# A change to a kernel

A Trainium2 kernel in Tile. Each change is traced through the code before it is run; then its result is given, and at the end why.

## The inputs

From the reference program:

~~~python
D_MODEL = 1024
BATCH = 1
SEQ = 256
DEPTH = 2
CHUNK = 64
Q_BLOCK = 128
N_MEM = 256
EPS = 1e-6
NEG_INF = -1e30
ROPE_THETA = 500000.0
RET_THETA = 10000.0
RET_HEADS = 4
RET_DK = 64
RET_DV = 128
MLA_HEADS = 8
MLA_Q_RANK = 256
MLA_KV_RANK = 128
MLA_NOPE = 64
MLA_ROPE = 32
MLA_DV = 64
DIFF_HEADS = 4
DIFF_HD = 64
DIFF_ROT = DIFF_HD // 4
N_BRANCH = 3
BRANCH_WIDTH = 512
CROSS_HEADS = 4
CROSS_HD = D_MODEL // CROSS_HEADS
D_FF = 2816
IN_SPLITS = (
    RET_HEADS * RET_DK,
    RET_HEADS * RET_DK,
    RET_HEADS * RET_DV,
    RET_HEADS * RET_DV,
    MLA_Q_RANK,
    MLA_KV_RANK + MLA_ROPE,
    2 * DIFF_HEADS * DIFF_HD,
    2 * DIFF_HEADS * DIFF_HD,
    2 * DIFF_HEADS * DIFF_HD,
    N_BRANCH * D_MODEL,
)
IN_WIDTH = sum(IN_SPLITS)
D_MIX = D_MODEL
SB_HEAD_DIM = 64
SB_HEADS = (D_MIX // 2) // SB_HEAD_DIM
SB_WIDTH = SB_HEADS * SB_HEAD_DIM
SB_BLOCK = 128
GLA_HEADS = 4
GLA_DV = (D_MIX // 2) // GLA_HEADS
GLA_DK = GLA_DV // 2
GLA_RANK = 16
N_GROUPS = 4
def setup_inputs(seed=0):
    out = dict(first_inputs(seed))
    for name, value in second_inputs(seed + 1).items():
        if name != "x":
            out[name + "_2"] = value
    return out
def setup_inputs(seed=0):
    import zlib
    import numpy as np
    out = dict(_drawn_inputs(seed))
    spreads = {}
    factors = {'mla_q_norm': 6.889,
     'mla_kv_norm': 3.339,
     'b_ada_2': 3.95,
     'norm_mix_2': 8.0,
     'norm_ffn_2': 8.0,
     'b_gk_2': 8.0,
     'q_gain_2': 8.0,
     'k_gain_2': 8.0,
     'gla_gain_2': 8.0,
     'b_router_grp_2': 8.0,
     'b_router_exp_2': 8.0}
    for name, (base, spread) in spreads.items():
        noise = np.random.default_rng([zlib.crc32(name.encode()), seed]).standard_normal(out[name].shape)
        drawn = base * np.exp(spread * noise) if base else spread * noise
        out[name] = __import__('jax').numpy.asarray(drawn.astype(out[name].dtype))
    for name, factor in factors.items():
        out[name] = (out[name] * factor).astype(out[name].dtype)
    return out
~~~

## The kernel

This version passes the check below. Parts that the changes do not touch are left out, as marked.

~~~python
import math
from collections import deque
from contextlib import ExitStack, nullcontext
import numpy as np
import concourse.bacc as bacc
import concourse.bass as bass
import concourse.tile as tile
from concourse import mybir
F32 = mybir.dt.float32
F32R = mybir.dt.float32r
BF16 = mybir.dt.bfloat16
I32 = mybir.dt.int32
# ... lines 13 to 27 left out
HALVES = tuple(d // 2 for d, _ in ROPE_SETS)
NROPE = sum(HALVES)
HALF = (slice(0, 512), slice(512, 1024))
CAP = 32
SPLITS = 8
RAWS = ["raw%d" % i for i in range(4)]
PAIRS = ["pair%d" % i for i in range(2)]
RAWS2, SPLITS2 = RAWS[:3], SPLITS - 2 * len(PAIRS)
EXTRA2 = RAWS[3:] + PAIRS
ADA_UP, ADA_K, ADA_DOWN = range(1, 9), (2, 3, 4, 5), (0, 4, 9, 13)
MIX2 = ("win2", "wlr", "w_out2")
ORDERED = {mybir.EngineType.PE, mybir.EngineType.Activation, mybir.EngineType.DVE, mybir.EngineType.Pool}
# ... lines 40 to 73 left out
    same = (i[:, None] // CHUNK) == (i[None, :] // CHUNK)
# ... lines 75 to 144 left out
class Stream:
    def __init__(self, kern, keys, limit=None):
        self.kern, self.keys = kern, list(keys)
        self.raws, self.ready = [], deque()
        self.free, self.tags = deque(RAWS), []
        self.slots, self.used, self.pair = deque(["hl"] * SPLITS2 + PAIRS), deque(), None
# ... lines 151 to 154 left out
    def load(self, limit=None):
        while len(self.raws) < len(self.keys) and len(self.raws) != limit:
            name, index, _ = self.keys[len(self.raws)]
# ... lines 158 to 163 left out
    def slot(self, i):
# ... lines 165 to 168 left out
        name, index, _ = self.keys[i]
        few = name in MIX2 and (name != "win2" or index[1] > 1)
        tag = next((t for t in self.slots if not few or t == "hl"), None)
        if tag is None:
            return None
        self.slots.remove(tag)
# ... lines 175 to 177 left out
        tile = self.kern.rawp.tile([128, 2048], F32R, tag=tag, name="pair")
# ... lines 179 to 181 left out
    def pump(self, n=SPLITS):
        while n and self.emitted < len(self.items):
            i, c0, w = self.items[self.emitted]
            if i >= len(self.raws):
                return
            place = self.slot(i)
            if place is None:
                return
            last = self.emitted + 1 == len(self.items) or self.items[self.emitted + 1][0] != i
            self.ready.append((i, self.kern.split(place, self.raws[i], c0, w, self.keys[i][2] and self.emitted % 2)))
            self.emitted += 1
            if last:
                self.taken(i)
            n -= 1
    def take(self, name, index):
        self.pump()
# ... lines 198 to 200 left out
    def release(self):
        tag = self.used.popleft()
        if tag:
            self.slots.append(tag)
    def raw(self, name, index):
# ... lines 206 to 210 left out
class Kernel:
# ... lines 212 to 215 left out
    def pool(self, name, bufs=1, **kw):
        return self.ctx.enter_context(self.tc.tile_pool(name=name, bufs=bufs, **kw))
# ... lines 218 to 223 left out
    def load(self, ap, tag, cut=False):
        raw = self.rawp.tile([128, 2048], F32, tag=tag, name="raw")
        if ap.shape[0] == 256:
            self.nc.sync.dma_start(raw.rearrange("p (b n) -> p b n", b=2), ap.rearrange("(b p) n -> p b n", b=2))
            return raw
        n = ap.shape[-1]
        for c in (slice(0, n // 2), slice(n // 2, n)) if cut else (slice(0, n),):
            self.nc.sync.dma_start(raw[:, c], ap[:, c])
        return raw
    def split(self, place, raw, c0, n, pool=False):
        nc = self.nc
        hi, lo = place[:, :n], place[:, 512:512 + n]
        nc.scalar.activation(hi, raw[:, c0:c0 + n], AF.Copy)
        eng = nc.gpsimd if pool else nc.vector
        eng.tensor_tensor(out=lo, in0=raw[:, c0:c0 + n], in1=hi.bitcast(F32), op=ALU.subtract)
        return hi, lo
    def hilo(self, hi, lo, src):
        self.nc.scalar.activation(hi, src, AF.Copy)
        self.nc.vector.tensor_sub(lo, src, hi.bitcast(F32))
    def mm3(self, out, x, w, start, stop):
        (xh, xl), (wh, wl) = x, w
        te = self.nc.tensor
        te.matmul(out, xh, wh, start=start, stop=False)
        te.matmul(out, xh, wl, start=False, stop=False)
        te.matmul(out, xl, wh, start=False, stop=stop)
# ... lines 249 to 266 left out
    def need(self, flag):
        for _ in range(1000):
# ... lines 269 to 274 left out
    def drain(self):
        for _ in range(1000):
# ... lines 277 to 282 left out
    def dense(self, keys, kt, n, lhs, outs, mid=None):
        total = len(keys) * kt
        for i, key in enumerate(keys):
            for s in range(kt):
                k = i * kt + s
                w = self.st.take(*key)
                for t in range(2):
                    self.mm3(outs[t][:, :n], lhs(k, t), w, k == 0, k == total - 1)
                self.st.release()
# ... lines 292 to 294 left out
    def staggered(self, keys, lhs):
        outs = self.mm("first")
        parts = []
        te = self.nc.tensor
        def run(t):
            for k0 in (0, 4):
                if t == 0:
                    parts.extend(self.st.take(*keys[k0 // 4]) for _ in range(4))
# ... lines 303 to 305 left out
                for k in range(k0, k0 + 4):
                    te.matmul(outs[t], lhs(k, t)[1], parts[k][0], start=False, stop=(k == 7))
                    if t == 1:
                        self.st.release()
                        self.st.pump(1)
        return outs, run
    def dense_out(self, keys, lhs, tail, closing=None, mid=(), ada=None):
        ys = [self.mm("y%d" % t) for t in range(2)]
# ... lines 314 to 316 left out
        for k, c in items[:head]:
            xs = [lhs(k, t) for t in range(2)]
            w = self.st.take(*keys[k // 2])
            for t in range(2):
                self.mm3(ys[t][c], xs[t], w, k == 0, k == total - 1)
            self.st.release()
# ... lines 323 to 325 left out
        xs = {(k, t): lhs(k, t) for k, _ in items[head:] for t in range(2)}
# ... lines 327 to 329 left out
        parts = [(k, c, self.st.take(*keys[k // 2])) for k, c in items[head:]]
        for c in range(2):
            for k, cc, w in parts:
                if cc == c:
                    self.mm3(ys[0][c], xs[k, 0], w, k == 0, k == total - 1)
        def rest(n, pump=0):
            for k, c, w in parts[:n]:
                self.mm3(ys[1][c], xs[k, 1], w, k == 0, k == total - 1)
                self.st.release()
            del parts[:n]
            self.st.pump(pump)
        return ys, rest
# ... lines 342 to 350 left out
        g = self.gainp.tile([128, 1024], F32, tag="gain", name="gain")
# ... lines 352 to 356 left out
    def to_fm_g(self, src, dst, nk):
        for k0 in range(0, nk, 4):
# ... lines 359 to 364 left out
            self.hilo(dst[0][:, k0:k0 + w, :], dst[1][:, k0:k0 + w, :], v)
            yield 0.5
    def to_fm(self, src, dst, nk):
        for _ in self.to_fm_g(src, dst, nk):
            pass
# ... lines 370 to 379 left out
    def A1(self, name):
        return self.A(name).rearrange("p a b -> p (a b)")
    def post_load(self, post):
        if post is None:
            return None
        if post[0] == "norm":
            return self.gain(post[1])
        return self.mod(*post[1:])
# ... lines 388 to 394 left out
    def add_post(self, y, t, post, g, u, junk):
        nc, x = self.nc, self.x[t]
        if post[0] == "gate":
            for i, c in enumerate(HALF):
                nc.vector.tensor_mul(u[:, c], y[i], g[:, c])
            yield
            for i, c in enumerate(HALF):
                nc.vector.tensor_add(x[:, c], x[:, c], u[:, c])
            yield
            return
        ms = self.small.tile([128, 2], F32, tag="ms", name="ms")
        rs = self.small.tile([128, 1], F32, tag="r", name="rs")
        f = 2.0 if post[2] else 1.0
        for i, c in enumerate(HALF):
            self.square_sum(ms[:, i:i + 1], y[i], D / f ** 2, junk[:, c])
            if i == 0:
                nc.vector.tensor_mul(u[:, c], y[i], g[:, c])
        self.rstd2(rs, ms, EPS * f ** 2)
        nc.vector.tensor_mul(u[:, HALF[1]], y[1], g[:, HALF[1]])
        yield
        for c in HALF:
            nc.vector.scalar_tensor_tensor(x[:, c], u[:, c], rs, x[:, c], op0=ALU.mult, op1=ALU.add)
        yield
    def pre_norm(self, x, g, sh, junk, h):
# ... lines 419 to 421 left out
        for i, c in enumerate(HALF):
# ... lines 423 to 426 left out
        if sh is not None:
            nc.vector.tensor_mul(h[:, HALF[1]], x[:, HALF[1]], g[:, HALF[1]])
        for c in HALF:
# ... lines 430 to 433 left out
    def boundary(self, ys, rest, post, gp, gn, first=None, filler=None):
        tiles = [(self.A1("u"), self.A1("h")) for t in range(2)]
        hT = self.new_h() if gn is not None else None
        posts = [self.add_post(ys[t], t, post, gp, *tiles[t]) if ys is not None else iter((0, 0)) for t in range(2)]
# ... lines 438 to 453 left out
        rest = rest or (lambda n, pump=0: None)
# ... lines 455 to 463 left out
        self.st.pump(2)
# ... lines 465 to 471 left out
    def finish(self, keys, lhs, post, pre, closing=None, mid=(), ada=None, tail=SPLITS, experts=False, **kw):
        gp = self.post_load(post)
# ... lines 474 to 476 left out
        ys, rest = self.dense_out(keys, lhs, tail, closing, mid, ada)
        if experts:
            return self.into_experts(ys, rest, gp, gn)
        return self.boundary(ys, rest, post, gp, gn, **kw)
    def setup(self):
        nc, a = self.nc, self.a
        self.queues, self.ready, self.clock, self.flags = (deque(), deque()), [0, 0], 0.0, set()
# ... lines 484 to 490 left out
        self.rawp = self.pool("raw")
# ... lines 492 to 496 left out
        for c in HALF:
# ... lines 498 to 502 left out
    def open_splits(self, keys, limit=None):
        self.hl_ctx = ExitStack()
        self.hlp = self.hl_ctx.enter_context(self.tc.tile_pool(name="hl", bufs=SPLITS - 2 * len(PAIRS), side="right"))
        if keys:
            self.st = Stream(self, keys, limit)
    def close_splits(self):
        self.hl_ctx.close()
    def setup_rope(self):
# ... lines 511 to 515 left out
        with self.tc.tile_pool(name="ropew", bufs=1) as wp:
            mrow = self.A1("mrow")[0:1, 0:256]
# ... lines 518 to 567 left out
    def ffn(self, l, which, hT, ps, pre, first):
# ... lines 569 to 571 left out
        with tc.tile_pool(name="ffn", bufs=1) as fp:
# ... lines 573 to 576 left out
            def act_T(j, act, ah, al):
# ... lines 578 to 582 left out
                self.hilo(ah, al, tp.rearrange("p (a b) -> p a b", a=2))
# ... lines 584 to 604 left out
    def rope(self, x, heads, si, rot, tmpp):
        nc = self.nc
        half = rot // 2
        o = sum(HALVES[:si])
        c = self.cos[:, :, o:o + half].unsqueeze(2).to_broadcast([128, 2, heads, half])
        s = self.sin[:, :, o:o + half].unsqueeze(2).to_broadcast([128, 2, heads, half])
        x1, x2 = x[:, :, :, 0:half], x[:, :, :, half:rot]
        t1, t2 = (tmpp.tile([128, 512], F32, tag="rt", name="rt")[:, :2 * heads * half].rearrange(
            "p (t h d) -> p t h d", t=2, h=heads) for _ in range(2))
# ... lines 614 to 637 left out
    def transposes(self, dst, blocks, rows=128):
        for _ in self.transposes_g(dst, blocks, rows):
            pass
# ... lines 641 to 645 left out
        te = self.nc.tensor
# ... lines 647 to 672 left out
        te = self.nc.tensor
# ... lines 674 to 697 left out
    def mix(self, l, hT, ps, pre):
# ... lines 699 to 704 left out
        with ExitStack() as es:
# ... lines 706 to 760 left out
            for half in range(2):
                ps = self.mm("mq%d" % half)
                for k in range(2):
                    w = self.st.take("wq_b", (l, 0))
                    for t in range(2):
                        self.mm3(ps[t][:, :384], lat(k, t), w, k == 0, k == 1)
                    self.st.release()
                dst = qtm[:, :, half * 4:(half + 1) * 4, :]
# ... lines 769 to 786 left out
            for half in range(2):
                pk = self.mm("mkv%d" % half)
                w = self.st.take("wkv_b", (l, 0))
                for t in range(2):
                    self.mm3(pk[t], lat(2, t), w, True, True)
                self.st.release()
                for t in range(2):
                    v = pk[t].rearrange("p (h d) -> p h d", h=4)
                    nc.scalar.activation(ktm[:, t, half * 4:half * 4 + 4, 0:64], v[:, :, 0:64], AF.Copy)
                    nc.vector.tensor_copy(
                        vm[:, t].rearrange("p (h d) -> p h d", h=8)[:, half * 4:half * 4 + 4, :], v[:, :, 64:128])
# ... lines 798 to 803 left out
            def latent_pairs():
                last = None
                for hp in range(5):
# ... lines 807 to 820 left out
                    if hp:
# ... lines 822 to 830 left out
                        self.hilo(mh[:, hp - 1, :], ml[:, hp - 1, :], o[:, :256])
# ... lines 832 to 933 left out
            for n, name in enumerate(("latent", "diff", "ret")):
                Gs = []
                for c in range(2):
                    ps = projection(6 + 2 * n + c, "gate")
# ... lines 938 to 974 left out
    def cross(self, l, fin, pre, first):
# ... lines 976 to 978 left out
        with ExitStack() as es:
# ... lines 980 to 985 left out
            def memory():
                for t in range(2):
                    m, mn = self.A1("m"), self.A1("mn")
# ... lines 989 to 1023 left out
            def heads(hs):
                last = None
                for h in list(hs) + [None]:
# ... lines 1027 to 1055 left out
                    if last is not None:
# ... lines 1057 to 1064 left out
                        for t in range(2):
                            self.hilo(ot[t][0][:, 2 * h0:2 * h0 + 2, :], ot[t][1][:, 2 * h0:2 * h0 + 2, :],
# ... lines 1067 to 1095 left out
    def ada_step(self, l, i, k, fp):
        nc = self.nc
        gain = {1: "n_mix2", 4: "n_ffn2"}.get(i)
# ... lines 1099 to 1120 left out
        def run(j):
            n, raw = self.st.raw(*self.ada_key(l, i, k)[:2])
            b, c = j // 2, HALF[j % 2]
            w, act = raw[:, b * 1024 + c.start:b * 1024 + c.stop], self.cact[:, 2 * k + b:2 * k + b + 1]
# ... lines 1125 to 1132 left out
            if j == 3:
                self.st.taken(n)
# ... lines 1135 to 1139 left out
    def setup_block2(self):
# ... lines 1141 to 1144 left out
        masks = self.A1("masks")[:, 0:384].rearrange("p (a b) -> p a b", a=3)
# ... lines 1146 to 1148 left out
        self.down = self.misc[:, 38:46]
# ... lines 1150 to 1175 left out
    def mix2(self, l, hT, ps, pre):
        nc, a, tc = self.nc, self.a, self.tc
        te, A, hfull = nc.tensor, self.A, self.hfull
# ... lines 1179 to 1185 left out
        self.rawc = self.moe_ctx.enter_context(tc.tile_pool(name="rawc", bufs=1))
        self.ahead = []
        def fetch(*places):
            for place in places:
                chunk = self.expert_load(l, len(self.ahead), place)()
                self.ahead.append((place, lambda chunk=chunk: chunk))
        fetch((self.rawc, "raw"), *[(self.rawp, tag) for tag in EXTRA2])
# ... lines 1193 to 1240 left out
        wlh, wll = self.st.take("wlr", (l,))
# ... lines 1242 to 1247 left out
        self.st.release()
# ... lines 1249 to 1291 left out
        def stick(pairs):
            ps = w = None
            for hp in list(pairs) + [None]:
                if w is not None:
# ... lines 1296 to 1302 left out
                    self.hilo(oh[:, last, :], ol[:, last, :], o[:, 0:256])
# ... lines 1304 to 1341 left out
        def linear():
# ... lines 1343 to 1357 left out
            S = self.A1("S")[:, 0:768].rearrange("p (a b c) -> p a b c", a=2, b=3)
# ... lines 1359 to 1436 left out
        def closing():
            es.close()
            self.rawa = self.moe_ctx.enter_context(tc.tile_pool(name="rawa", bufs=3))
        out = self.finish([("w_out2", (l, i)) for i in range(4)], lo, ("gate", l, 2), pre, closing=closing, experts=True,
# ... lines 1441 to 1443 left out
    def halves(self):
        return [self.A1("raw"), self.A1("raw")]
    def expert_load(self, l, i, pool):
        q, k = divmod(i, 12)
        ap = self.a["w_gu"][l, q, k] if k < 8 else self.a["w_dn"][l, q, k - 8]
        def run():
            if callable(pool):
                raws = pool()
                for j, raw in enumerate(raws):
                    self.nc.sync.dma_start(raw, ap[:, j * 1024:(j + 1) * 1024])
                return lambda e: raws[e // 2][:, e % 2 * 512:(e % 2 + 1) * 512]
            raw = pool[0].tile([128, 2048], F32, tag=pool[1], name="raw")
            self.nc.sync.dma_start(raw, ap)
            return lambda e: raw[:, e * 512:(e + 1) * 512]
        return run
    def spread(self, l, pre):
        ids = [(l, 5)] + ([] if pre is None else [(pre[1], pre[2] + 1), (pre[1], pre[2])])
        rows = self.A1("rows")
        for j, (m, i) in enumerate(ids):
            self.nc.sync.dma_start(rows[j:j + 1, :], self.mod_dram[m:m + 1, i * D:(i + 1) * D])
        self.vectors = []
        n = len(ids)
        for j in range(n):
            g = self.gainp.tile([128, 1024], F32, tag="gain", name="vector")
            for i, c in enumerate(HALF):
                ps = self.bank("vector")
                self.nc.tensor.matmul(ps, self.ident[0:n, j:j + 1].to_broadcast([n, 128]), rows[0:n, c], start=True, stop=True)
                self.copy(g[:, c], ps)
            self.vectors.append(g)
    def router_bias(self, i):
        nc, te, l = self.nc, self.nc.tensor, self.layer
        work = self.A1("rb")
        rows, sh, total = work[0:8, 0:128], work[:, 128:136], work[:, 136:172]
        terms = work[:, 172:460].rearrange("p (k e) -> p k e", k=8)
        nc.sync.dma_start(rows, self.mod_dram[l, i * D:(i + 1) * D].rearrange("(k p) -> k p", p=128))
        yield 8
        tp = self.tp("shT")
        te.transpose(tp[:, 0:8], rows, self.ident[0:8, 0:8])
        nc.vector.tensor_copy(sh, tp[:, 0:8])
        nc.gpsimd.tensor_tensor(out=terms, in0=self.wr.rearrange("p (k e) -> p k e", k=8),
                                in1=sh.unsqueeze(2).to_broadcast([128, 8, 36]), op=ALU.mult)
        yield 3
        nc.vector.reduce_sum(total, terms.rearrange("p k e -> p e k"), AX.X)
        yield 2
        tp = self.tp("rbias")
        te.matmul(tp[:, 0:36], self.ones, total, start=True, stop=True)
        self.rbias = self.small.tile([128, 36], F32, tag="rbias", name="rbias", bufs=1)
        nc.vector.tensor_add(self.rbias, tp[:, 0:36], self.br)
        yield 0
    def into_experts(self, ys, rest, gate, gn):
        nc, x = self.nc, self.x
        gain, sh = gn
        tiles = [(self.A1("u"), self.A1("h")) for t in range(2)]
        self.router = self.mm("router")
        ms = [self.small.tile([128, 2], F32, tag="ms", name="ms") for t in range(2)]
        self.rs = [self.small.tile([128, 1], F32, tag="rse%d" % t, name="rs", bufs=1) for t in range(2)]
        hT = [self.A("hT").rearrange("p a (k t) -> p (a k) t", k=4) for t in range(2)]
        def add(t):
            (u, h), pool = tiles[t], nc.gpsimd
            a, b = HALF
            for i in (0, 1):
                nc.vector.tensor_mul(u[:, HALF[i]], ys[t][i], gate[:, HALF[i]])
            later, now = (nc.vector, pool) if t == 0 else (pool, nc.vector)
            later.tensor_tensor(out=x[t][:, b], in0=x[t][:, b], in1=u[:, b], op=ALU.add)
            nc.vector.tensor_add(x[t][:, a], x[t][:, a], u[:, a])
            nc.vector.tensor_mul(h[:, a], x[t][:, a], gain[:, a])
            now.tensor_tensor(out=h[:, b], in0=x[t][:, b], in1=gain[:, b], op=ALU.mult)
            self.square_sum(ms[t][:, 0:1], x[t][:, a], D, u[:, a])
        def logits(t, i, scalar):
            tp = self.tp("hT")
            for j in range(4):
                k = 4 * i + j
                nc.tensor.transpose(tp[:, j * 128:(j + 1) * 128], tiles[t][1][:, k * 128:(k + 1) * 128], self.ident)
            v = tp.rearrange("p (a b) -> p a b", a=4)
            if scalar:
                nc.scalar.activation(hT[t][:, 4 * i:4 * i + 4, :], v, AF.Copy)
            else:
                nc.vector.tensor_copy(hT[t][:, 4 * i:4 * i + 4, :], v)
            yield
            for k in range(4 * i, 4 * i + 4):
                nc.tensor.matmul(self.router[t][:, 0:36], hT[t][:, k, :], self.wr[:, k * 36:(k + 1) * 36],
                                 start=(k == 0), stop=(k == 7))
            yield
        def scaled(t):
            u, h = tiles[t]
            for c in HALF:
                nc.scalar.activation(u[:, c], h[:, c], AF.Copy, scale=self.rs[t])
                nc.gpsimd.tensor_tensor(out=u[:, c], in0=u[:, c], in1=sh[:, c], op=ALU.add)
            return u
        L = self.small.tile([128, 2, 36], F32, tag="L", name="L", bufs=1)
        def scale_logits(t):
            nc.vector.scalar_tensor_tensor(L[:, t, :], self.router[t][:, 0:36], self.rs[t], self.rbias,
                                           op0=ALU.mult, op1=ALU.add)
        add(0)
        self.square_sum(ms[0][:, 1:2], x[0][:, HALF[1]], D, tiles[0][0][:, HALF[1]])
        rest(8)
        a, b = logits(0, 0, True), logits(0, 1, True)
        next(a), next(b), next(a), next(b)
        add(1)
        self.rstd2(self.rs[0], ms[0])
        a, b = logits(1, 0, True), logits(1, 1, False)
        next(a)
        self.square_sum(ms[1][:, 1:2], x[1][:, HALF[1]], D, tiles[1][0][:, HALF[1]])
        self.rstd2(self.rs[1], ms[1])
        next(b), next(a), next(b)
# ... lines 1549 to 1554 stand in the diff
        with self.moe_ctx as es:
# ... lines 1556 to 1562 stand in the diff
            m1, m2, e2, w1, comb = T1("m1"), T1("m2"), T1("e2"), T1("w1"), T1("comb", 32)
            with tc.manual_schedule(engines=ORDERED):
                gl = L[:, :, 0:4]
                el = L[:, :, 4:36].rearrange("p t (g e) -> p t g e", g=4)
                gmax, gfirst, goh = T1("gmax"), T1("gfirst"), T1("goh", 4)
                ve.reduce_max(gmax, gl, AX.X)
                ve.tensor_tensor(out=goh, in0=gl, in1=gmax.unsqueeze(2).to_broadcast([128, 2, 4]), op=ALU.is_ge)
                ve.tensor_sub(ge, gl, gmax.unsqueeze(2).to_broadcast([128, 2, 4]))
                nc.scalar.activation(ge, ge, AF.Exp)
                ve.tensor_mul(goh, goh, self.down[:, 0:4].unsqueeze(1).to_broadcast([128, 2, 4]))
                ve.reduce_max(gfirst, goh, AX.X)
                ve.tensor_tensor(out=goh, in0=goh, in1=gfirst.unsqueeze(2).to_broadcast([128, 2, 4]), op=ALU.is_equal)
                se, sl = T1("se", 4, 8), T1("sl", 8)
                ve.tensor_mul(se, el, goh.unsqueeze(3).to_broadcast([128, 2, 4, 8]))
                ve.reduce_sum(sl, se.rearrange("p t g e -> p t e g"), AX.X)
                work, cnt = r2.tile([128, 8, 128], F32, tag="xg", name="work", bufs=2), T1("cnt", 8)
                gt, ge2 = [work[:, i, :].rearrange("p (t a b) -> p t a b", t=2, a=8) for i in range(2)]
                va = sl.unsqueeze(2).to_broadcast([128, 2, 8, 8])
                vb = sl.unsqueeze(3).to_broadcast([128, 2, 8, 8])
                ve.tensor_tensor(out=ge2, in0=va, in1=vb, op=ALU.is_ge)
                ve.tensor_tensor(out=gt, in0=va, in1=vb, op=ALU.is_gt)
                ve.tensor_mul(ge2, ge2, self.misc[:, 46:110].rearrange("p (a b) -> p a b", a=8).unsqueeze(1)
                              .to_broadcast([128, 2, 8, 8]))
                ve.tensor_max(gt, gt, ge2)
                ve.reduce_sum(cnt, gt, AX.X)
                selb = sm.tile([128, 2, 32], BF16, name="selb")
                gb = goh.unsqueeze(3).to_broadcast([128, 2, 4, 8])
                for t in range(2):
                    ve.scalar_tensor_tensor(selb[:, t, :].rearrange("p (g e) -> p g e", g=4),
                                            cnt[:, t, :].unsqueeze(1).to_broadcast([128, 4, 8]), 1.5, gb[:, t],
                                            op0=ALU.is_lt, op1=ALU.mult)
                count = self.tp("rank")
                te.matmul(count[:, 0:32], self.beforeb, selb[:, 0, :], start=True, stop=True)
                te.matmul(count[:, 32:64], self.onesb, selb[:, 0, :], start=True, stop=False)
                te.matmul(count[:, 32:64], self.beforeb, selb[:, 1, :], start=False, stop=True)
                te.matmul(count[:, 64:96], self.onesb, selb[:, 0, :], start=True, stop=False)
                te.matmul(count[:, 64:96], self.onesb, selb[:, 1, :], start=False, stop=True)
                rank, cmax, cint = T1("rank", 32), sm.tile([128, 1], F32, name="cmax"), sm.tile([128, 1], I32, name="cint")
                ve.tensor_scalar(rank, selb, -4096.0, 4096.0, op0=ALU.mult, op1=ALU.add)
                ve.tensor_add(rank, rank, count[:, 0:64].rearrange("p (t e) -> p t e", t=2))
            def weights():
                ve.reduce_sum(gs, ge, AX.X)
                ve.reciprocal(gs, gs)
                ve.tensor_scalar(o1, cnt, 0.5, None, op0=ALU.is_lt)
                ve.scalar_tensor_tensor(o2, cnt, 1.5, o1, op0=ALU.is_lt, op1=ALU.subtract)
                ve.reduce_max(m1, sl, AX.X)
                ve.tensor_mul(v2, o2, sl)
                ve.reduce_sum(m2, v2, AX.X)
                ve.tensor_sub(e2, m2, m1)
                nc.scalar.activation(e2, e2, AF.Exp)
                ve.tensor_scalar_add(w1, e2, 1.0)
                ve.reciprocal(w1, w1)
                ve.tensor_mul(w1, w1, gs)
                ve.tensor_mul(e2, e2, w1)
                ve.tensor_mul(o1, o1, w1.unsqueeze(2).to_broadcast([128, 2, 8]))
                ve.tensor_mul(o2, o2, e2.unsqueeze(2).to_broadcast([128, 2, 8]))
                ve.tensor_add(o1, o1, o2)
                ve.tensor_mul(comb.rearrange("p t (g e) -> p t g e", g=4), gb, o1.unsqueeze(2).to_broadcast([128, 2, 4, 8]))
            gain = lambda: self.gainp.tile([128, 1024], F32, tag="gain", name="raw")
            vectors = [lambda: [gain(), gain()], lambda: [self.A1("raw"), gain()]]
            free = [(self.rawp, tag) for tag in RAWS2]
            ring = [(self.rawa, "raw")] * 3 + [(rawb, "raw")] * 3
            def one_round(ahead):
                order = [load for _, load in ahead]
                if ahead:
                    places = deque(free + ring + vectors)
                    again = [place for place, _ in ahead if place != (self.hp, "hh")]
                    again = deque(again + list(places))
                else:
                    places, again = deque(), deque([(self.rawc, "raw")] + [(self.rawp, t) for t in EXTRA2] + ring)
                while len(order) < 96:
                    if not places:
                        places, again = again, deque(again)
                    place = places.popleft()
                    if len(order) < 24 or place not in vectors:
                        order.append(self.expert_load(l, len(order), place))
                def expert():
                    return order.pop(0)()
                P = [self.A1("P%d" % t) for t in range(2)]
                def places(e0, n):
                    for t in range(2):
                        ve.tensor_tensor(out=P[t].rearrange("p (e c) -> p e c", c=CAP)[:, e0:e0 + n, :],
                                         in0=rank[:, t, e0:e0 + n].unsqueeze(2).to_broadcast([128, n, CAP]),
                                         in1=self.misc[:, 2:2 + CAP].unsqueeze(1).to_broadcast([128, n, CAP]),
                                         op=ALU.is_equal)
                def gather(q, cuts=((0, 4), (4, 8)), xg=None):
                    if xg is None:
                        xg = r2.tile([128, 8, 128], F32, tag="xg", name="xg", bufs=2)
                    for k0, k1 in cuts:
                        ps = self.bank("gather")
                        for k in range(k0, k1):
                            for t in range(2):
                                te.matmul(ps[:, (k - k0) * 128:(k - k0 + 1) * 128], hm[t][:, k * 128:(k + 1) * 128],
                                          P[t][:, q * 128:(q + 1) * 128], start=(t == 0), stop=(t == 1))
                        v = ps[:, 0:(k1 - k0) * 128].rearrange("p (b s) -> p b s", b=k1 - k0)
                        if k0 < 4:
                            nc.scalar.activation(xg[:, k0:k1, :], v, AF.Copy)
                        else:
                            ve.tensor_copy(xg[:, k0:k1, :], v)
                    return xg
                def gate_up(q, k):
                    w = expert()
                    for e in range(4):
                        te.matmul(gu[32 * e:32 * e + 32, :], xg[:, k, 32 * e:32 * e + 32], w(e),
                                  start=(k == 0), stop=(k == 7))
                ys = [self.mm("ymoe%d" % t) for t in range(2)]
                gu = self.tp("gu")
                with tc.manual_schedule(engines=ORDERED) if ahead else nullcontext():
                    places(0, 4)
                    xg = gather(0, {0: ((0, 1), (1, 2)), 1: ((2, 4),), 3: ((4, 8),)}[0])
                    for k in range(8):
                        if k and k in {0: ((0, 1), (1, 2)), 1: ((2, 4),), 3: ((4, 8),)}:
                            gather(0, {0: ((0, 1), (1, 2)), 1: ((2, 4),), 3: ((4, 8),)}[k], xg)
                        gate_up(0, k)
                        if k == 0:
                            for e0, n in ((4, 4), (8, 8), (16, 8), (24, 8)):
                                places(e0, n)
                            if ahead:
                                weights()
                                ve.reduce_max(cmax, count[:, 64:96], AX.X)
                                ve.tensor_copy(cint, cmax)
                        if k == 7:
                            comb_tp = self.tp("comb")
                            for i in range(8):
                                for t in range(2):
                                    te.matmul(comb_tp[:, i * 4:(i + 1) * 4], P[t][:, i * 128:(i + 1) * 128],
                                              comb[:, t, i * 4:(i + 1) * 4], start=(t == 0), stop=(t == 1))
                            cw, cs = r2.tile([128, 8, 4], F32, name="cw"), r2.tile([128, 8], F32, name="cs")
                            ve.tensor_mul(cw, comb_tp[:, 0:32].rearrange("p (q e) -> p q e", q=8),
                                          self.misc[:, 34:38].unsqueeze(1).to_broadcast([128, 8, 4]))
                            ve.reduce_sum(cs, cw, AX.X)
                for q in range(8):
                    if q:
                        gu = self.tp("gu")
                        for k in range(8):
                            gate_up(q, k)
                    if q == 4 and ahead:
                        self.spread(l, pre)
                    if q < 7:
                        xg = gather(q + 1)
                    sil = r2.tile([128, 256], F32, tag="sil", name="sil", bufs=1)
                    nc.scalar.activation(sil, gu[:, 0:256], AF.Silu)
                    ve.scalar_tensor_tensor(sil, sil, cs[:, q:q + 1], gu[:, 256:512], op0=ALU.mult, op1=ALU.mult)
                    tp = self.tp("actT")
                    for f in range(2):
                        te.transpose(tp[:, f * 128:(f + 1) * 128], sil[:, f * 128:(f + 1) * 128], self.ident)
                    for t in range(2):
                        te.transpose(tp[:, 256 + t * 128:256 + (t + 1) * 128],
                                     P[t][:, q * 128:(q + 1) * 128], self.ident)
                    aT = r2.tile([128, 2, 128], F32, tag="aT", name="aT", bufs=1)
                    PT = r2.tile([128, 2, 128], F32R, tag="PT", name="PT", bufs=1)
                    ve.tensor_copy(aT, tp[:, 0:256].rearrange("p (f s) -> p f s", f=2))
# ... lines 1715 to 1734 stand in the diff
                        nc.sync.dma_start(self.out[t * 128:(t + 1) * 128, c], self.x[t][:, c])
            one_round(self.ahead)
            if pre is None:
                store()
# ... lines 1739 to 1744 stand in the diff
                    ve.tensor_scalar_add(rank, rank, -float(CAP))
                    one_round([])
                if pre is None:
                    store()
        if pre is None:
            return None
        gn = self.vectors[1:]
        self.open_splits(None)
        with tc.manual_schedule(engines=ORDERED):
            self.st.load()
            return self.boundary(None, lambda n, pump=0: self.st.pump({1: 0, 2: 0, 4: 4}[n]), None, None, gn,
                                 first=[("win2", (1, 0)), ("win2", (1, 1))])
    def body(self):
        self.setup()
        a = self.a
        keys = []
        for l in range(DEPTH):
            keys += self.ffn_keys(l, "1") + self.mix_keys(l) + self.cross_keys(l) + self.ffn_keys(l, "2")
        gn = lambda n, l, i: ("norm", a[n][l, i])
        pair = lambda name, l: [(name, (l, 0)), (name, (l, 1))]
        with self.tc.manual_schedule(engines=ORDERED):
            with ExitStack() as self.ctx:
                gain = self.pre_load(gn("g_ffn1", 0, 0))
                self.open_splits(keys + self.mix2_keys(0), 2)
                self.nc.sync.dma_start(self.x[1], a["x"][128:256, :])
                self.ada_setup()
                self.st.load()
                self.cb = self.pool("const1")
                h, ps = self.boundary(None, lambda n, pump=0: self.st.pump({1: 0, 2: 0, 4: 2}[n]), None, None, gain,
                                      first=pair("w13_1", 0))
                self.nc.scalar.activation(self.cact, self.cact, AF.Silu)
                self.spawn(self.setup_rope(), 50)
                for l in range(DEPTH):
                    h, ps = self.ffn(l, "1", h, ps, gn("g_mix", l, 0), pair("win", l))
                    fin = self.mix(l, h, ps, gn("g_cross", l, 0))
                    h, ps = self.cross(l, fin, gn("g_ffn2", l, 0), pair("w13_2", l))
                    pre, first = (gn("g_ffn1", 1, 0), pair("w13_1", 1)) if l == 0 else (("mod", 0, 0), pair("win2", 0))
                    h, ps = self.ffn(l, "2", h, ps, pre, first)
        with ExitStack() as self.ctx:
            self.cb = self.pool("const2")
            for l in range(DEPTH):
                with self.tc.manual_schedule(engines=ORDERED):
                    if l == 0:
                        self.setup_block2()
                    hm, logits = self.mix2(l, h, ps, ("mod", l, 3))
                nxt = self.moe(l, hm, logits, ("mod", 1, 0) if l == 0 else None)
                if nxt is not None:
                    h, ps = nxt
    def run(self):
        with self.ctx0:
            self.body()
            if not self.stored:
                for t in range(2):
                    self.nc.sync.dma_start(self.out[t * 128:(t + 1) * 128, :], self.x[t])
def build(nc, arrays):
    aps = {n: nc.dram_tensor(n, v.shape, mybir.dt.from_np(v.dtype), kind="ExternalInput").ap() for n, v in arrays.items()}
    out = nc.dram_tensor("out", (T, D), F32, kind="ExternalOutput").ap()
    with tile.TileContext(nc) as tc:
        Kernel(nc, tc, aps, out).run()
def kernel(**inputs):
    from concourse.bass_utils import run_bass_kernel_spmd
    arrays = {n: np.ascontiguousarray(v) for n, v in lay_out(**{k: np.asarray(v) for k, v in inputs.items()}).items()}
    nc = bacc.Bacc("TRN2", target_bir_lowering=False, num_devices=1)
    build(nc, arrays)
    nc.finalize()
    res = run_bass_kernel_spmd(nc, [arrays], core_ids=[0])
    return np.asarray(res.results[0]["out"]).reshape(1, T, D)
~~~

## The check

Each version is built for the chip and then run in the instruction-level simulator with its race detector on. The run must end, and the outputs must be finite and agree with the reference within bounds. A version can fail by a data race, a semaphore race, a deadlock, NaN or inf, wrong values, a read of memory that it has not written, or a refusal by the build. The simulator fills memory that was never written with NaN and refuses most reads of bytes that still belong to an earlier tile. Tile gives a tile its slot at its first write; tiles of one tag take their slots in the order in which the code first writes them, while other ready work may be reordered; a deadlock over slots is found when the kernel is built.

## Change 1, to the kernel above

~~~diff
--- before.py
+++ after.py
@@ -1549,6 +1549,11 @@
         scale_logits(0)
         scale_logits(1)
         return [scaled(t) for t in range(2)], L
+    def gated_add(self, ys, half, us):
+        c = HALF[half]
+        for t in range(2):
+            self.nc.vector.tensor_mul(us[t][:, c], ys[t][half], self.vectors[0][:, c])
+            self.nc.vector.tensor_add(self.x[t][:, c], self.x[t][:, c], us[t][:, c])
     def moe(self, l, hm, L, pre):
         nc, a, tc = self.nc, self.a, self.tc
         te, ve = nc.tensor, nc.vector
@@ -1556,7 +1561,6 @@
             sm = es.enter_context(tc.tile_pool(name="moes", bufs=1, side="right"))
             r2 = es.enter_context(tc.tile_pool(name="round2", bufs=2, side="right"))
             rawb = es.enter_context(tc.tile_pool(name="rawb", bufs=3, side="right"))
-            post = ("gate", l, 5)
             def T1(name, *shape):
                 return sm.tile([128, 2] + list(shape), F32, name=name)
             ge, gs, o1, o2, v2 = T1("ge", 4), T1("gs"), T1("o1", 8), T1("o2", 8), T1("v2", 8)
@@ -1715,20 +1719,30 @@
                     nc.scalar.activation(PT, tp[:, 256:512].rearrange("p (f s) -> p f s", f=2), AF.Copy)
                     dn = self.mm("dn")
                     y = self.hp.tile([128, 2, 2, 512], F32R, tag="hh", name="y")
-                    for half in range(2):
-                        for f in range(2):
-                            w = expert()
-                            for e in range(4):
-                                te.matmul(dn[half][32 * e:32 * e + 32, :], aT[:, f, 32 * e:32 * e + 32], w(e),
-                                          start=(f == 0), stop=(f == 1))
-                        self.hilo(y[:, 0, half, :], y[:, 1, half, :], dn[half])
-                        for t in range(2):
-                            for i in range(2):
+                    def down(half, f):
+                        w = expert()
+                        for e in range(4):
+                            te.matmul(dn[half][32 * e:32 * e + 32, :], aT[:, f, 32 * e:32 * e + 32], w(e),
+                                      start=(f == 0), stop=(f == 1))
+                    def combine(half):
+                        for i in range(2):
+                            for t in range(2):
                                 te.matmul(ys[t][half], PT[:, t, :], y[:, i, half, :],
                                           start=(q == 0 and i == 0), stop=(q == 7 and i == 1))
-                for t in range(2):
-                    for _ in self.add_post(ys[t], t, post, self.vectors[0], self.A1("u"), None):
-                        pass
+                    down(0, 0)
+                    down(0, 1)
+                    self.hilo(y[:, 0, 0, :], y[:, 1, 0, :], dn[0])
+                    down(1, 0)
+                    combine(0)
+                    if q == 7:
+                        us = [self.A1("u") for t in range(2)]
+                        self.gated_add(ys, 0, us)
+                    down(1, 1)
+                    with tc.manual_schedule(engines=ORDERED) if q == 7 else nullcontext():
+                        self.hilo(y[:, 0, 1, :], y[:, 1, 1, :], dn[1])
+                        combine(1)
+                        if q == 7:
+                            self.gated_add(ys, 1, us)
             def store():
                 for c in HALF:
                     for t in range(2):
@@ -1739,6 +1753,8 @@
                 self.stored = True
             if pre is not None:
                 self.st = Stream(self, self.mix2_keys(1), 2)
+                self.st.slots.rotate(len(PAIRS))
+                self.st.pump(2 * len(PAIRS))
             n = nc.values_load(cint[0:1, 0:1], min_val=0, max_val=T)
             with tc.If(n > CAP):
                 with tc.For_i(0, T // CAP - 1, 1):
~~~

### Trace

1. The diff, hunk by hunk.
 - Hunk 1 adds `gated_add`: VectorE reads `ys[t][half]` in PSUM and `self.vectors[0]`, writes `us[t]` and `self.x[t]`.
 - Hunk 2 drops the local `post`.
 - Hunk 3 splits the down projection into `down(half, f)` and `combine(half)`, swaps the i and t loops, and moves half 0 of the gated add ahead of `down(1, 1)` at q = 7. Two `self.A1("u")` tiles are live together, and a manual schedule covers the end of q = 7.
 - Hunk 4 rotates `self.st.slots` by 2 and calls `self.st.pump(4)` before `values_load` and `tc.If`. It touches tags pair0 and pair1 of `self.rawp`.

2. Operands of `gated_add`. `tensor_mul(us[t][:, c], ys[t][half], self.vectors[0][:, c])` has one PSUM input and one SBUF input, all on 128 partitions. The PSUM page allows VectorE at most one tensor input from PSUM, so this is legal. `self.vectors` is set by `self.spread(l, pre)` at `q == 4 and ahead`, before q = 7 of round one; later rounds reuse it. The writer precedes the reader.

3. Accumulation into `ys`. For q = 0, half = 0, the order is now i=0,t=0; i=0,t=1; i=1,t=0; i=1,t=1. `start=(q == 0 and i == 0)` fires once for each t, and a different `ys[t][half]` receives each. Do two open groups share a bank? Each output is 512 fp32 columns, a whole 2 KiB bank, so no start clears another group's bits. At q = 3 no start or stop is set. At q = 7, i = 1 closes each group. The sums keep their terms.

4. Order of `expert()` pops. The old order was (half 0, f 0), (0, 1), (1, 0), (1, 1). The new calls are `down(0, 0)`, `down(0, 1)`, `down(1, 0)`, `down(1, 1)`, the same four. Per q that is 8 + 4 = 12 pops, and 8 × 12 = 96 matches `while len(order) < 96`.

5. Does half 0 of the gated add read a finished sum? At q = 7, `combine(0)` has stopped both half-0 groups, and Tile records the read after write on those banks. `down(1, 1)` writes `dn[1]`, a different bank. The `y` halves are separate slices: `combine(0)` reads half 0, and the later `hilo` writes half 1. Nothing unordered appears.

6. The `u` tiles. `scaled` returns `u`, so `hm` holds two of that tag, still read by gathers inside the `If`. The old code took its next `u` tiles one after the other through `add_post`. Now `us` holds both, with us[0] last read by `gated_add(ys, 1, us)` after us[1] is first written. That needs two slots beyond `hm`. The buffer count is left out, so this is left open.

7. Hunk 4, the slots. `self.slots` starts as `deque(["hl"] * SPLITS2 + PAIRS)` with SPLITS2 = 8 - 4 = 4: hl, hl, hl, hl, pair0, pair1. `rotate(2)` gives pair0, pair1, hl, hl, hl, hl. The hl pool is opened only later by `self.open_splits(None)`, so the question is whether the pump reaches an hl slot. The expected first keys are win2 (1,0) and (1,1), as `first=` indicates. For them `few` needs `index[1] > 1`, so it is false and `next(...)` yields pair0. A pair tile is `[128, 2048]`, while `split` uses `place[:, :n]` and `place[:, 512:512 + n]`, 1024 columns each, so one pair holds two splits. Four pumps take pair0 twice and pair1 twice and stop. No hl tile is requested. Part of `slot` is left out, but the printed sizes and `pump(2 * len(PAIRS))` agree.

8. What the pump writes. `split` issues `nc.scalar.activation(hi, raw[:, c0:c0 + n], AF.Copy)` and a subtract into `lo`. These are the first writes of the two pair tiles, so each takes the slot of its tag. `self.rawp = self.pool("raw")` has `bufs=1`: one slot per tag. Earlier users, the round-one chunks in `EXTRA2`, have all been read by the end of `one_round(self.ahead)`, so the slots can be had.

9. Who reads those splits? They sit in `self.st.ready` until `take`, called by the matmuls of `self.boundary(..., first=[("win2", (1, 0)), ("win2", (1, 1))])` and beyond. That call stands after the `tc.If` block. Tile's release of a tile depends on all its accessors, so pair0 and pair1 stay held until matmuls that follow the `If`.

10. Does the body of the `If` want those tags? It calls `one_round([])`. There `ahead` is empty, so `again = deque([(self.rawc, "raw")] + [(self.rawp, t) for t in EXTRA2] + ring)`, with `EXTRA2 = RAWS[3:] + PAIRS` = raw3, pair0, pair1. That gives 1 + 3 + 6 = 10 places. Load 0 goes to rawc, 1 to raw3, 2 to (rawp, "pair0"), 3 to (rawp, "pair1"); loads 12 and 13 return to them, and load 92 is again pair0. Each calls `pool[0].tile([128, 2048], F32, tag=pool[1], name="raw")` and writes it by `dma_start`.

11. The meeting. Load 2 in the body needs the only pair0 slot. That slot belongs to the stream's split, first written before the `If`. It is released after a matmul behind the `If`, and that matmul cannot be placed before the body, which is one unit in the schedule: its other operand is computed from `self.x`, which `gated_add` in the body updates. Could the scheduler let the body go first? First writes of one tag follow code order, and the split is written earlier in the code, so it cannot. The body waits for the release, and the release waits for code after the body.

12. Does the runtime condition rescue it? The slots are assigned when the kernel is built, and the body is built whether or not `n > CAP` holds. The stream's own loads escape this: two raws with limit 2 use the front of `RAWS`, and the body uses no tag of `RAWS2`. The pair tags have no such separation. For l = 1, `pre` is None and the pump is skipped, but l = 0 is built first and already contains the cycle.

13. Weighing. The arithmetic, banks and pop order of the down projection hold; the `u` count is a second possible slot shortage that the printed lines do not settle. The cycle on pair0 and pair1 across the `If` follows from the printed lines on every schedule. The forecast is a deadlock over slots, found while the kernel is built.

Verdict before the run: it deadlocks (chance of passing: 4 in 100).

### Result

The version deadlocked.

~~~text
DeadlockException: Deadlock detected!
Tile raw_16441 (needed by I-16442, InstDMACopy from kernel.py::231) is waiting for a slot of tag 'raw1' of pool 'raw' (bufs=1); all of that tag's slots are held by raw_15336.
Tile raw_16532 (needed by I-16533, InstDMACopy from kernel.py::231) is waiting for a slot of tag 'raw2' of pool 'raw' (bufs=1); all of that tag's slots are held by raw_15348.
Tile raw_15424 (needed by I-15366, BassTileConditionalBlock from kernel.py::1759) is waiting for a slot of tag 'pair0' of pool 'raw' (bufs=1); all of that tag's slots are held by pair_15338.
Tile raw_16635 (needed by I-16636, InstDMACopy from kernel.py::231) is waiting for a slot of tag 'raw0' of pool 'raw' (bufs=1); all of that tag's slots are held by raw_15350.
Tile gain_17311 (needed by I-17312, InstDMACopy from kernel.py::352) is waiting for a slot of tag 'gain' (without tag= or offset=, a tile's tag is its name) of pool 'gain' (bufs=3); all of that tag's slots are held by vector_14867, vector_14874, vector_14881.
If the tiles on a line above must be live at the same time, raise bufs= for their tag or give some of them another tag.
  line 1824, in kernel: build(nc, arrays)
  line 1818, in build: with tile.TileContext(nc) as tc:
~~~

## Trying a fix

Step 11 found this fault: `pair_15338` holds the only pair0 slot, and conditional block I-15366 needs it for `raw_15424`. Where `pre` is set, the repair must keep PAIRS, hence pair1 too, out of the body's places while the early pump stays.

~~~diff
--- before.py
+++ after.py
@@ -1634,5 +1634,6 @@
                     again = deque(again + list(places))
                 else:
-                    places, again = deque(), deque([(self.rawc, "raw")] + [(self.rawp, t) for t in EXTRA2] + ring)
+                    extra = EXTRA2 if pre is None else RAWS[3:]
+                    places, again = deque(), deque([(self.rawc, "raw")] + [(self.rawp, t) for t in extra] + ring)
                 while len(order) < 96:
                     if not places:
~~~

For l = 0 the body cycles over 8 places, rawc, raw3 and the ring of 6, so no load in it asks for a pair slot. Space does not grow and the 96 loads keep their order. The message names holders of raw0, raw1 and raw2 only, so raw3 is likely free. Risks left are the manual schedule inside the body and the changed order in which hl and pair slots return during `mix2`. Both look sound, so a pass is likelier than not. Chance of passing: 80 in 100.

The patched version passed the check.

The build now orders both layers' conditional blocks, and the race detector and the values agree; the version was not run on a chip. The patch cures the fault for the check and keeps the early pump. It gives up two load places, pair0 and pair1, in the body at l = 0; at l = 1 the body keeps all 10. Moving the pump behind the `If` would also break the cycle, but would undo that part of the change. That raw3 is free rested on left-out lines, and the pass bears it out.

## Why change 1 failed

The deciding rule is Tile's: a conditional block is scheduled as one unit, and a tile keeps its slot until its accessors are done; the message shows the effect. Before the change the new stream split nothing into a pair tile ahead of the `If`, so no such tile waited there for a reader behind it. The lines on raw0, raw1, raw2 and gain are likely consequences of the same stall.

On a chip. The build stops while the instructions are being ordered, so no program exists and nothing reaches a chip.

The trace in hindsight. The forecast was right, and steps 9 to 11 decided it. The counts of step 10 hold.

Step 12 is false in "two raws with limit 2": the message shows three held, on raw0, raw1 and raw2, likely because the pump finished a raw and more were loaded. Its conclusion stands, since the body uses no tag of `RAWS2`.

Step 7 rested partly on left-out lines of `slot` and on expected keys. Step 6 left the `u` slots open; the message names no such tag, and the patched version passes with both `us` tiles.

To carry over. When the first write of a tile is moved ahead of a `tc.If` and its reader stays behind, list every tag that the conditional body allocates, including those reached through a place list. Check that the tiles held across the block leave each of those tags the slots that the body needs; a tag with one slot leaves none.
